# A change to a kernel

A Trainium2 kernel in Tile for eight cores. Each change is traced through the code before it is run; then its result is given, and at the end why.

## The inputs

From the reference program:

~~~python
D_MODEL = 1024
BATCH = 1
SEQ = 2048
DEPTH = 1
D_MIX = D_MODEL
D_LRU = D_MIX // 2
LRU_HEADS = 8
LRU_HEAD_DIM = D_LRU // LRU_HEADS
LRU_CONV = 4
LRU_C = 8.0
D_POOL = D_MIX - D_LRU
POOL_WINDOWS = (2, 4, 8, 16)
POOL_GROUPS = len(POOL_WINDOWS)
POOL_GROUP_DIM = D_POOL // POOL_GROUPS
D_IN = 2 * D_LRU + D_POOL
D_FF = 3 * D_MODEL
FFN_CONV = 3
D_PLE = 256
EPS = 1e-6
kernel_name = 'hybrid_rglru_pool_block'
_drawn_inputs = setup_float32
def setup_float32(seed: int = 0) -> dict:
    key = jax.random.key(0)
    ks = jax.random.split(key, 26)
    f32 = jnp.float32
    def nrm(k, shape, fan_in):
        return jax.random.normal(k, shape, f32) * (fan_in ** -0.5)
    def gain(k, shape):
        return 1.0 + 0.05 * jax.random.normal(k, shape, f32)
    def small(k, shape):
        return 0.02 * jax.random.normal(k, shape, f32)
    a_target = jax.random.uniform(ks[9], (DEPTH, D_LRU), f32, 0.9, 0.999)
    base = a_target ** (1.0 / LRU_C)
    lam = jnp.log(base) - jnp.log1p(-base)
    return {
        'x': jax.random.normal(ks[0], (BATCH, SEQ, D_MODEL), f32),
        'p': jax.random.normal(ks[1], (DEPTH, BATCH, SEQ, D_PLE), f32),
        'g_mix': gain(ks[2], (DEPTH, D_MODEL)),
        'w_in': nrm(ks[3], (DEPTH, D_MODEL, D_IN), D_MODEL),
        'w_conv_lru': nrm(ks[4], (DEPTH, LRU_CONV, D_LRU), LRU_CONV),
        'b_conv_lru': small(ks[5], (DEPTH, D_LRU)),
        'w_a': nrm(ks[6], (DEPTH, LRU_HEADS, LRU_HEAD_DIM, LRU_HEAD_DIM), LRU_HEAD_DIM),
        'b_a': small(ks[7], (DEPTH, D_LRU)),
        'w_x': nrm(ks[8], (DEPTH, LRU_HEADS, LRU_HEAD_DIM, LRU_HEAD_DIM), LRU_HEAD_DIM),
        'b_x': small(ks[10], (DEPTH, D_LRU)),
        'lam': lam,
        'w_pool': nrm(ks[11], (DEPTH, POOL_GROUPS, POOL_GROUP_DIM, POOL_GROUP_DIM), POOL_GROUP_DIM),
        'b_pool': small(ks[12], (DEPTH, D_POOL)),
        'pool_scale': gain(ks[13], (DEPTH, D_POOL)),
        'w_out': nrm(ks[14], (DEPTH, D_MIX, D_MODEL), D_MIX),
        'g_ffn': gain(ks[15], (DEPTH, D_MODEL)),
        'w_up': nrm(ks[16], (DEPTH, D_MODEL, 2 * D_FF), D_MODEL),
        'w_conv_ffn': nrm(ks[17], (DEPTH, FFN_CONV, 2 * D_FF), FFN_CONV),
        'b_conv_ffn': small(ks[18], (DEPTH, 2 * D_FF)),
        'w_down': nrm(ks[19], (DEPTH, D_FF, D_MODEL), D_FF),
        'g_ple': gain(ks[20], (DEPTH, D_MODEL)),
        'w_ple_gate': nrm(ks[21], (DEPTH, D_MODEL, D_MODEL), D_MODEL),
        'b_ple_gate': small(ks[22], (DEPTH, D_MODEL)),
        'w_ple_proj': nrm(ks[23], (DEPTH, D_PLE, D_MODEL), D_PLE),
        'g_final': gain(ks[24], (D_MODEL,)),
    }
def setup_float32(seed=0):
    import zlib
    import numpy as np
    out = dict(_drawn_inputs(seed))
    spreads = {}
    factors = {'b_a': 36.713,
     'b_x': 28.019,
     'b_pool': 4.837,
     'b_conv_ffn': 4.577,
     'g_ple': 8.0,
     'b_ple_gate': 47.963}
    for name, (base, spread) in spreads.items():
        noise = np.random.default_rng([zlib.crc32(name.encode()), seed]).standard_normal(out[name].shape)
        drawn = base * np.exp(spread * noise) if base else spread * noise
        out[name] = __import__('jax').numpy.asarray(drawn.astype(out[name].dtype))
    for name, factor in factors.items():
        out[name] = (out[name] * factor).astype(out[name].dtype)
    return out
def setup_inputs():
    return {k: jnp.asarray(v).astype(jnp.bfloat16) for k, v in setup_float32(0).items()}
~~~

## The kernel

This version passes the check below. Parts that the changes do not touch are left out, as marked.

~~~python
from contextlib import ExitStack
import numpy as np
from concourse import bass, mybir
from concourse.libnrt import (PhysicalAddress, get_dma_mask_from_physical,
                              logical_to_physical_core_id)
from concourse.masks import make_identity
AF = mybir.ActivationFunctionType
ALU = mybir.AluOpType
F32 = mybir.dt.float32
BF16 = mybir.dt.bfloat16
ET = mybir.EngineType
AX = mybir.AxisListType
ALL = ("core_a", "core_b", "hbm")
P = 128
D = 1024
T = 256
HF = 2
J = T + HF
HX = 18
NX = T + HX
W = 512
KD = D // P
FF = 3072
NP = FF // P
EPS = 1e-6
GROUPS = [list(range(8))]
WINDOWS = (2, 4, 8, 16)
def input_shard_spec():
    return {"p": (None, None, ALL, None)}
def _core_tables():
    t = np.zeros((8, 64 + 64 + 80), np.float32)
    for c in range(8):
        t[c, 0] = 1.0 if c > 0 else 0.0
        m = np.array([1.0 if r < c else 0.0 for r in range(8)], np.float32)
        t[c, 8:40] = np.tile(m, 4)
        later = 1.0 - m
        later[0] = 0.0
        t[c, 40:72] = np.tile(later, 4)
        m[0] = 0.0
        t[c, 152:184] = np.tile(m, 4)
        for g, w in enumerate(WINDOWS):
            for j in range(HX):
                tok = c * T - HF + j
                t[c, 80 + g * HX + j] = w / min(max(tok, 0) + 1, w)
    return t
def kernel(tc, ins, outs):
    nc = tc.nc
# ... lines 48 to 56 left out
    NT = tab_np.shape[1]
    tab_d = nc.inline_tensor(tab_np, name="core_tab")
    with ExitStack() as es:
        cst = es.enter_context(tc.sbuf_pool(name="cst", bufs=1))
        wp = es.enter_context(tc.sbuf_pool(name="wp", bufs=7))
        wd = es.enter_context(tc.sbuf_pool(name="wd", bufs=6))
        es.enter_context(tc.manual_schedule(engines={ET.PE, ET.SP}))
        ps = es.enter_context(tc.psum_pool(name="ps", bufs=8))
        front = ExitStack()
        front.enter_context(tc.manual_schedule(engines={ET.Activation, ET.DVE, ET.Pool}))
        def bank(name, dt=F32):
            return ps.tile([P, W if dt == F32 else 2 * W], dt, name=name, tag="bk")
        def wchunk(src2d, c, name, parts=1, hold=False):
            t = wp.tile([P, KD, W], BF16, name=name, tag="w")
            if hold:
                gate_loads(t)
            n = W // parts
            for h in range(parts):
                nc.sync.dma_start(
                    out=t[:, :, h * n:(h + 1) * n],
                    in_=src2d[:, c * W + h * n:c * W + (h + 1) * n].rearrange("(k p) f -> p k f", p=P))
            return t
        xo = cst.tile([P, 2, D], BF16, name="xo")
        xh = cst.tile([P, D], BF16, name="xh")
        tab = cst.tile([P, NT], F32, name="tab")
        wab = cst.tile([P, 2, 4, P], BF16, name="wab")
        stA = cst.tile([P, P], BF16, name="stA")
        stB = cst.tile([P, P], BF16, name="stB")
        warm = cst.tile([P, W], BF16, name="warm")
        eps = cst.tile([P, 1], F32, name="eps")
        dve.memset(eps[:], EPS)
        nc.scalar.preload_act_table_set("natural_log_exp_and_others")
        dve.memset(warm[:], 0.0)
        dve.memset(stA[:], 0.0)
        dve.memset(xh[:], 0.0)
        dve.memset(wab[:], 0.0)
        ident = cst.tile([P, P], BF16, name="ident")
        make_identity(nc, ident[:])
        every = cst.tile([P, 8, 8], F32, name="every")
        exch = ExitStack()
        xcc = exch.enter_context(tc.collective(replica_groups=GROUPS, shared_outs=[every[:]], sems=1))
        for a in range(2):
            nc.sync.dma_start(out=xo[:, a, :], in_=x[0, bass.ds(pid * T + a * P, P), :])
        hoff = (pid_act + 7) % 8 * T + (T - HX)
        nc.scalar.dma_start(out=xh[:HX], in_=x[0, bass.ds(hoff, HX), :])
        w_in = ins["w_in"][0]
        nc.sync.dma_start(
            out=tab[:], in_=tab_d[bass.ds(pid, 1), :].partition_broadcast(P))
        def rows_of(names, t):
            r, at = 0, {}
            for k, eng in names:
                ap = ins[k][0]
                ap = ap.rearrange("k c -> (k c)") if len(ap.shape) == 2 else ap
                m = ap.shape[0] // P
                eng.dma_start(out=t[r:r + m, :], in_=ap.rearrange("(r c) -> r c", c=P))
                at[k] = r
                r += m
            return at, r
        stL = cst.tile([12, P], BF16, name="stL")
        nc.scalar.dma_start(out=stL[0:4], in_=ins["lam"][0].rearrange("(r c) -> r c", c=P))
        nc.scalar.dma_start(out=stL[4:12], in_=ins["g_mix"][0].rearrange("(r c) -> r c", c=P))
        atA, nA = rows_of((("w_conv_lru", nc.sync), ("b_conv_lru", pool),
                           ("b_a", pool), ("b_x", pool)), stA)
        w_lru = wchunk(w_in, 0, "w_lru", 2)
        for q, nm in enumerate(("w_a", "w_x")):
            wv = ins[nm][0].rearrange("(c two) i j -> two i c j", two=2)
            for h in range(2):
                pool.dma_start(out=wab[h * 64:(h + 1) * 64, q, :, h * 64:(h + 1) * 64], in_=wv[h])
        mhalf = cst.tile([P, 5], F32, name="mhalf")
        dve.memset(mhalf[:, :1], -0.5)
        dve.memset(mhalf[:, 1:], -1.0)
        mean1 = cst.tile([P, P], BF16, name="mean1")
        dve.memset(mean1[:], 1.0 / D)
        wps = bank("wps")
        for i in range(8):
            mm(wps[:], warm[:, :P], warm[:], start=True, stop=True)
        w_pl = wchunk(w_in, 2, "w_pl")
        atB, nB = rows_of([(k, nc.sync) for k in ("b_pool", "pool_scale", "g_ffn", "g_ple")], stB)
        wpool = cst.tile([P, 4, P], BF16, name="wpool")
        nc.sync.dma_start(out=wpool[:], in_=ins["w_pool"][0].rearrange("g c d -> c g d"))
        stf = cst.tile([96, 2, P], BF16, name="stf")
        wcf = ins["w_conv_ffn"][0].rearrange("k (r c) -> (k r) c", c=P)
        nc.sync.dma_start(out=stf[0:96, 0, :], in_=wcf[0:96])
        nc.sync.dma_start(out=stf[0:48, 1, :], in_=wcf[96:144])
        nc.sync.dma_start(out=stf[48:96, 1, :], in_=ins["b_conv_ffn"][0].rearrange("(r c) -> r c", c=P))
        w_gt = wchunk(w_in, 1, "w_gt")
        w_out = [wchunk(ins["w_out"][0], c, f"w_out{c}") for c in (0, 1)]
        ptok = cst.tile([P, 2, 256], BF16, name="ptok")
        wproj = cst.tile([P, 2, D], BF16, name="wproj")
        def transpose_cols(src, n, name):
            pst = bank("pst", BF16)
            nc.tensor.transpose(pst[:, :n], src, ident[:n, :n])
            t = cst.tile([P, n], F32, name=name)
            dve.tensor_copy(t[:], pst[:, :n])
            return t
        mxs = ExitStack()
        mx = mxs.enter_context(tc.sbuf_pool(name="mx", bufs=1))
        stat = cst.tile([P, 8], F32, name="stat")
        sm = cst.tile([P, 24, 4], F32, name="sm")
        ab, e, d2, s, s2, q, sp, s4 = (sm[:, i, :] for i in range(8))
        junk = mx.tile([P, D], BF16, name="junk", tag="j1")
        junk2 = mx.tile([P, D], BF16, name="junk2", tag="j2")
        rst = cst.tile([P, 4], F32, name="rst")
        dgr = mx.tile([P, 3, P], BF16, name="dgr")
# ... lines 161 to 163 left out
        dve.scalar_tensor_tensor(junk2[:, X1:], xo[:, 1, X1:], 1.0 / D, xo[:, 1, X1:], ALU.mult, ALU.mult,
                                 accum_out=stat[:, 3:4])
        dve.tensor_scalar(stat[:, 4:5], stat[:, 3:4], EPS, None, ALU.add)
        for i in range(4):
            mm(wps[:], warm[:, :P], warm[:], start=True, stop=True)
        lamT = transpose_cols(stL[:], 12, "lamT")
        for i in range(4):
            mm(wps[:], warm[:, :P], warm[:], start=True, stop=True)
        lam = lamT[:, 0:4]
        dve.tensor_scalar(sp, lam, -1.0, 0.0, ALU.mult, ALU.max)
        act(junk[:], xo[:, 0, :], AF.Square, scale=1.0 / 32, accum_out=stat[:, 0:1])
        act(junk[:, :X1], xo[:, 1, :X1], AF.Square, scale=1.0 / 32, accum_out=stat[:, 2:3])
        act(rst[:, 0:2], stat[:, 0:2], AF.Ln, bias=eps[:])
        act(rst[:, 2:3], stat[:, 2:3], AF.Ln, bias=stat[:, 4:5])
        act(rst[:, 0:2], rst[:, 0:2], AF.Exp, scale=-0.5)
        act(rst[:, 2:3], rst[:, 2:3], AF.Exp, scale=-0.5)
        act(ab, lam, AF.Abs)
        act(e, ab, AF.Exp, scale=-1.0)
        dve.tensor_scalar(dgr[:, 0, :], ident[:], rst[:, 0:1], None, ALU.mult)
        dve.tensor_scalar(dgr[:, 2, :HX], ident[:, :HX], rst[:, 1:2], tab[:, 0:1], ALU.mult, ALU.mult)
        dve.tensor_scalar(dgr[:, 1, :], ident[:], rst[:, 2:3], None, ALU.mult)
        colA = transpose_cols(stA[:], P, "colA")
        def ca_(nm, i=0, n=1):
            return colA[:, atA[nm] + i:atA[nm] + i + n]
        uT = mx.tile([P, KD, NX], BF16, name="uT", tag="uT")
        pts = [bank("ptr") for _ in range(KD)]
        def first_rows(k):
            mm(pts[k][:, HX:HX + P], xo[:, 0, k * P:(k + 1) * P], dgr[:, 0, :], start=True, stop=True,
               skip_group_check=True)
        for k in range(KD - 1):
            first_rows(k)
        for k in range(KD):
            pt_ = pts[k]
            if k == KD - 1:
                first_rows(k)
            sl = slice(k * P, (k + 1) * P)
            mm(pt_[:, HX + P:NX], xo[:, 1, sl], dgr[:, 1, :], start=False, stop=True, skip_group_check=True)
            mm(pt_[:, 0:HX], xh[:, sl], dgr[:, 2, :HX], start=False, stop=True, skip_group_check=True)
            if k % 2 == 0:
                dve.tensor_scalar(uT[:, k, :], pt_[:, :NX], lamT[:, 4 + k:5 + k], None, ALU.mult)
            else:
                act(uT[:, k, :], pt_[:, :NX], AF.Identity, scale=lamT[:, 4 + k:5 + k])
        nc.scalar.preload_act_table_set("exp_and_others")
        half = cst.tile([P, 28], F32, name="half")
        pool.tensor_scalar(half[:], colA[:, atA["w_conv_lru"]:atA["w_conv_lru"] + 28], 0.5, 1.0, ALU.mult, ALU.mult)
        one = 1.0
        pool.tensor_scalar(d2, e, 2.0, one, ALU.add, ALU.mult)
        pool.tensor_tensor(d2, d2, mhalf[:, 1:5], ALU.pow)
        pool.tensor_tensor(s, e, d2, ALU.mult)
        pool.tensor_tensor(s2, s, s, ALU.mult)
        pool.tensor_scalar(q, s2, 1.0 / 13, 1.0 / 11, ALU.mult, ALU.add)
        for c_ in (9, 7, 5, 3, 1):
            pool.tensor_tensor(q, q, s2, ALU.mult)
            pool.tensor_scalar(q, q, 1.0 / c_, one, ALU.add, ALU.mult)
        pool.tensor_tensor(q, q, s, ALU.mult)
        pool.tensor_scalar(q, q, 2.0, one, ALU.mult, ALU.mult)
        pool.tensor_tensor(sp, q, sp, ALU.add)
        pool.tensor_scalar(s4, sp, 4.0, one, ALU.mult, ALU.mult)
        def hc(nm, i):
            o = atA[nm] - atA["w_conv_lru"] + i
            return half[:, o:o + 1]
        def inproj(w, c, lo, name, z=None, ks=range(KD)):
            z = z or bank(name)
            for k in ks:
                mm(z[:, :NX - lo], w[:, k, c * P:(c + 1) * P], uT[:, k, lo:],
                   start=(k == 0), stop=(k == KD - 1))
            return z
        LZ = HX - HF - 3
        NL = NX - LZ
        NZ = NX - 1
        xc = mx.tile([P, 4, J], F32, name="xc")
        xcb = mx.tile([P, 4, J], BF16, name="xcb")
        tg = mx.tile([P, 4, 2, J], F32, name="tg")
        vv = mx.tile([P, 4, J], F32, name="vv")
        vs = mx.tile([P, 4], F32, name="vs")
        av = mx.tile([P, 4, J], F32, name="av")
        a2 = mx.tile([P, 4, J], F32, name="a2")
        tt = mx.tile([P, 4, J], F32, name="tt", tag="tt")
        hh = mx.tile([P, 4, J], F32, name="hh")
        pp = xc
        zp = mx.tile([P, 4, NZ], BF16, name="zp")
        yT = mx.tile([P, KD, J], BF16, name="yT")
        mine = mx.tile([P, 4, 2], F32, name="mine")
        zero = mx.tile([P, J], F32, name="zero")
        wpa = cst.tile([P, 3, 4, P], BF16, name="wpa")
        pool.memset(zero[:], 0.0)
        def conv_act(c, z):
            if c == 0:
                dve.tensor_scalar(xc[:, c, :], z[:, 3:3 + J], hc("w_conv_lru", 12 + c), hc("b_conv_lru", c),
                                  ALU.mult, ALU.add)
                return
            act(xc[:, c, :], z[:, 3:3 + J], AF.Identity, scale=hc("w_conv_lru", 12 + c),
                bias=hc("b_conv_lru", c))
        def conv(*steps):
            for c, k in steps:
                dve.scalar_tensor_tensor(xcb[:, c, :] if k == 2 else xc[:, c, :], zs[c][:, k:k + J],
                                         hc("w_conv_lru", 4 * k + c), xc[:, c, :], ALU.mult, ALU.add)
        def mask_xc(pr):
            m = pr_(xcb, pr)[:, :, 0:HF]
            dve.tensor_scalar(m, m, tab[:, 0:1], None, ALU.mult)
        def gate(c):
            for q_, nm in enumerate(("b_a", "b_x")):
                g = bank("g")
                mm(g[:, :J], wab[:, q_, c, :], xcb[:, c, :], start=True, stop=True)
                act(tg[:, c, q_, :], g[:, :J], AF.Tanh, bias=hc(nm, c))
        def vcol(c):
            dve.scalar_tensor_tensor(vv[:, c, :], tg[:, c, 0, :], 1.0, s4[:, c:c + 1].to_broadcast([P, J]),
                                     ALU.add, ALU.mult, accum_out=vs[:, c:c + 1])
        def pr_(t, pr):
            return t[:, 2 * pr:2 * pr + 2, :]
        def gx(pr):
            return tg[:, 2 * pr:2 * pr + 2, 1, :]
        def pool_in(g, z=None):
            if z is None:
                z = inproj(w_pl, g, 1, "zp")
            if g == 3:
                return z
            act(zp[:, g, :], z[:, :NZ], AF.Identity)
        l1 = mx.tile([P, 4, NZ], BF16, name="l1", tag="l1")
        l2 = mx.tile([P, 3, NZ], BF16, name="l2", tag="l2")
        def pool_sums(g):
            pool.tensor_tensor(l1[:, g, 1:], zp[:, g, 1:], zp[:, g, :NZ - 1], ALU.add)
            if g:
                pool.tensor_tensor(l2[:, g - 1, 3:], l1[:, g, 3:], l1[:, g, 1:NZ - 2], ALU.add)
        def p_scan(c):
            dve.tensor_tensor_scan(pp[:, c, :], av[:, c, :], zero[:], 1.0, ALU.mult, ALU.add)
        zs = [inproj(w_lru, c, LZ, "zl") for c in range(4)]
        for g, w in enumerate(WINDOWS):
            pool.tensor_scalar(wpa[:, 0, g, :], wpool[:, g, :], 1.0 / w, 1.0, ALU.mult, ALU.mult)
            pool.tensor_scalar(wpa[:, 1, g, :], wpool[:, g, :], -1.0, 1.0, ALU.mult, ALU.mult)
        for c in range(3):
            conv_act(c, zs[c])
        conv((0, 0), (0, 1), (1, 0), (0, 2), (1, 1))
        gate(0)
        conv((2, 0), (1, 2), (2, 1))
        conv_act(3, zs[3])
        pool_in(0)
        vcol(0)
        gate(1)
        conv((3, 0), (2, 2), (3, 1))
        vcol(1)
        conv((3, 2),)
        mask_xc(0)
        pool_in(1)
        pool_sums(0)
        pool_sums(1)
        z2 = inproj(w_pl, 2, 1, "zp", None, range(5))
        gate(2)
        inproj(w_pl, 2, 1, "zp", z2, range(5, KD))
        gate(3)
        act(pr_(tt, 0), pr_(vv, 0), AF.Tanh)
        act(pr_(a2, 0), pr_(vv, 0), AF.Exp, scale=-2.0)
        dve.scalar_tensor_tensor(gx(0), gx(0), 1.0, pr_(xcb, 0), ALU.add, ALU.mult)
        vcol(2)
        pst = bank("pst", BF16)
        nc.tensor.transpose(pst[:, 192:192 + nB], stB[:nB], ident[:nB, :nB])
        for i in range(2):
            nc.tensor.transpose(pst[:, 96 * i:96 * i + 96], stf[:, i, :], ident[:96, :96])
        cols = cst.tile([P, 192 + nB], F32, name="cols")
        dve.tensor_copy(cols[:], pst[:, :192 + nB])
        colB = cols[:, 192:192 + nB]
        def cb_(nm, i=0, n=1):
            return colB[:, atB[nm] + i:atB[nm] + i + n]
        bps = sm[:, 12, :]
        vcol(3)
        dve.tensor_copy(zp[:, 2, :], z2[:, :NZ])
        zp3 = pool_in(3)
        mask_xc(1)
        act(pr_(tt, 1), pr_(vv, 1), AF.Tanh)
        act(pr_(a2, 1), pr_(vv, 1), AF.Exp, scale=-2.0)
        dve.tensor_tensor(vs[:], vs[:], vv[:, :, T], ALU.subtract)
        dve.scalar_tensor_tensor(gx(1), gx(1), 1.0, pr_(xcb, 1), ALU.add, ALU.mult)
        dve.tensor_tensor(vs[:], vs[:], vv[:, :, T + 1], ALU.subtract)
        dve.scalar_tensor_tensor(pr_(tt, 0), pr_(a2, 0), 1.0, pr_(tt, 0), ALU.add, ALU.mult)
        dve.tensor_copy(zp[:, 3, :], zp3[:, :NZ])
        dve.scalar_tensor_tensor(pr_(tt, 1), pr_(a2, 1), 1.0, pr_(tt, 1), ALU.add, ALU.mult)
        act(pr_(av, 0), pr_(vv, 0), AF.Exp, scale=-1.0)
        NS = NZ - J + HX
        o = NZ - J
        l3 = mx.tile([P, NS], F32, name="l3", tag="j2")
        lw = mx.tile([P, 2, NZ], BF16, name="lw", tag="j1")
        sbc = mx.tile([P, 4, HX], BF16, name="sbc")
        def small(g, src):
            pool.tensor_tensor(sbc[:, g, :], src[:, o:NS], tab[:, 80 + g * HX:80 + (g + 1) * HX], ALU.mult)
        def third(g, dst):
            pool.tensor_tensor(dst[:, 7:], l2[:, g - 1, 7:], l2[:, g - 1, 3:NZ - 4], ALU.add)
        small(0, l1[:, 0])
        small(1, l2[:, 0])
        pool.tensor_tensor(bps, cb_("b_pool", 0, 4), cb_("pool_scale", 0, 4), ALU.mult)
        pool_sums(2)
        third(2, lw[:, 0])
        small(2, lw[:, 0])
        pool_sums(3)
        third(3, lw[:, 1])
        pool.tensor_tensor(l3[:, 15:NS], lw[:, 1, 15:NS], lw[:, 1, 7:NS - 8], ALU.add)
        small(3, l3)
        yps = [bank("yp") for _ in range(2)]
        hps = {}
        def wo(d, k):
            return w_out[d // 4][:, k, (d % 4) * P:(d % 4 + 1) * P]
        def residual(*ds_):
            for d in ds_:
                hp = hps[d]
                sl = slice(d * P, (d + 1) * P)
                mm(hp[:, 0:HF], xh[:, sl], ident[:, HX - HF:HX], start=True, stop=False,
                   skip_group_check=True)
                for a in range(2):
                    mm(hp[:, HF + a * P:HF + (a + 1) * P], xo[:, a, sl], ident[:], start=False, stop=False,
                       skip_group_check=True)
        def pool_half(ds_, ks):
            for k in ks:
                for d in ds_:
                    mm(hps[d][:, :J], wo(d, 4 + k), yT[:, 4 + k, :], start=False, stop=False,
                       skip_group_check=True)
        def pool_out(g):
            yp = yps[g % 2]
            src = (l1[:, 0], l2[:, 0], lw[:, 0], lw[:, 1])[g]
            mm(yp[:, :J], wpa[:, 1, g, :], zp[:, g, o:], start=True, stop=False, skip_group_check=True)
            for sft in range(0, WINDOWS[g], 8):
                mm(yp[:, HX:J], wpa[:, 0, g, :], src[:, o + HX - sft:NZ - sft], start=False,
                   stop=False, skip_group_check=True)
            mm(yp[:, 0:HX], wpa[:, 0, g, :], sbc[:, g, :], start=False, stop=True, skip_group_check=True)
        def pool_act(g):
            if g == 1:
                dve.tensor_scalar(yT[:, 5, :], yps[1][:, :J], cb_("pool_scale", 1), bps[:, 1:2], ALU.mult, ALU.add)
                return
            act(yT[:, 4 + g, :], yps[g % 2][:, :J], AF.Identity, scale=cb_("pool_scale", g), bias=bps[:, g:g + 1])
        gg = vv
        zg = [inproj(w_gt, c, HX - HF, "zg") for c in (0, 1)]
        pool_out(0)
        pool_out(1)
        zg += [inproj(w_gt, c, HX - HF, "zg") for c in (2, 3)]
        p_scan(0)
        p_scan(1)
        act(mine[:, :, 0], vs[:], AF.Exp, scale=-1.0)
        pool_act(0)
        act(pr_(tt, 0), pr_(tt, 0), AF.Sqrt)
        act(pr_(tt, 1), pr_(tt, 1), AF.Sqrt)
        act(pr_(av, 1), pr_(a2, 1), AF.Sqrt)
        pool_act(1)
        for pr in range(2):
            if pr == 0:
                dve.tensor_tensor(gx(pr), pr_(tt, pr), gx(pr), ALU.mult)
            for c in (2 * pr, 2 * pr + 1):
                if pr == 1:
                    pool.tensor_tensor(tg[:, c, 1, :], tt[:, c, :], tg[:, c, 1, :], ALU.mult)
                dve.tensor_tensor_scan(hh[:, c, :], av[:, c, :], tg[:, c, 1, :], 0.0, ALU.mult, ALU.add)
        dve.tensor_copy(mine[:, :, 1], hh[:, :, T - 1])
        (recv,) = xcc.sems
        xcc.remote_dma_broadcast_einops(
            every[:], mine[:].rearrange("p a b -> p (a b)"), remote_sem=recv,
            repeat="R p f -> S p R f")
        xcc.wait_inc(recv, 16, acquire=[every[:]])
        exch.close()
        for d in (0, 1):
            hps[d] = bank("hp")
        residual(0, 1)
        pool_half((0, 1), (0, 1))
        for c in range(4):
            act(gg[:, c, :], zg[c][:, :J], AF.Gelu_apprx_tanh)
        for g in (2, 3):
            pool_out(g)
            pool_act(g)
        nc.scalar.preload_act_table_set("natural_log_exp_and_others")
        def gated(c):
            dve.tensor_tensor(pp[:, c, :], pp[:, c, :], gg[:, c, :], ALU.mult)
        for c in range(4):
            pool.tensor_tensor(hh[:, c, :], hh[:, c, :], gg[:, c, :], ALU.mult)
        gated(0)
        gated(1)
        p_scan(2)
        p_scan(3)
        ca = mx.tile([P, 4, 8], F32, name="ca")
        ch = mx.tile([P, 4, 8], F32, name="ch")
        co = mx.tile([P, 4, 8], F32, name="co")
# ... lines 439 to 444 left out
        gated(2)
        dve.tensor_tensor(flat(ca[:]), flat(ca[:]), tab[:, 40:72], ALU.add)
        gated(3)
        dve.tensor_tensor_scan(flat(co[:]), flat(ca[:]), flat(ch[:]), 0.0, ALU.mult, ALU.add)
        for c in range(4):
            dve.scalar_tensor_tensor(yT[:, c, :], pp[:, c, :], co[:, c, 7:8], hh[:, c, :],
                                     ALU.mult, ALU.add)
        hT = cst.tile([P, KD, J], BF16, name="hT")
        vT = cst.tile([P, KD, J], BF16, name="vT")
        hg = cst.tile([P, KD, J], BF16, name="hg")
        sq = mx.tile([P, KD, J], BF16, name="sq", tag="dgc")
        for d in (6, 7, 2, 3, 4, 5):
            hps[d] = bank("hp")
        for ds_ in ((2, 3, 4, 5), (6, 7)):
            residual(*ds_)
            pool_half(ds_, (0, 1))
        pool_half(range(KD), (2, 3))
        def sumsq(d):
            mm(ss[:, :J], mean1[:], sq[:, d, :], start=(d == 3), stop=(d == KD - 1))
        def lru_half(d, ks):
            for k in ks:
                mm(hps[d][:, :J], wo(d, k), yT[:, k, :], start=False, stop=(k == 3), skip_group_check=True)
        for d in range(4):
            lru_half(d, (0, 1))
        for d in range(KD):
            hp = hps[d]
            lru_half(d, (2, 3) if d < 4 else range(4))
            if d >= 6:
                act(hT[:, d, :], hp[:, :J], AF.Identity)
            act(sq[:, d, :], hp[:, :J], AF.Square)
            if d in (1, 3, 5):
                pool.tensor_tensor(sq[:, d, :], sq[:, d, :], sq[:, d - 1, :], ALU.add)
                act(hT[:, d, :], hp[:, :J], AF.Identity)
            elif d < 6:
                dve.tensor_copy(hT[:, d, :], hp[:, :J])
            if d == 5:
                dve.tensor_tensor(sq[:, 3, :], sq[:, 3, :], sq[:, 1, :], ALU.add)
            if d >= 1:
                e_ = pool if d - 1 in (0, 2) else dve
                e_.tensor_scalar(hg[:, d - 1, :], hT[:, d - 1, :], cb_("g_ffn", d - 1), 1.0, ALU.mult, ALU.mult)
        dve.tensor_scalar(hg[:, 7, :], hT[:, 7, :], cb_("g_ffn", 7), 1.0, ALU.mult, ALU.mult)
        dve.tensor_tensor(sq[:, 7, :], sq[:, 7, :], sq[:, 6, :], ALU.add)
        dve.tensor_scalar(hg[:, :, 0:HF], hg[:, :, 0:HF], tab[:, 0:1], None, ALU.mult)
        acc = {}
        ss = bank("ss")
        def h1_rows(a, ds_):
            for d in ds_:
                mm(acc[a][d // 4][:, (d % 4) * P:(d % 4 + 1) * P],
                   hT[:, d, HF + a * P:HF + (a + 1) * P], ident[:],
                   start=(d % 4 == 0), stop=False, skip_group_check=True)
        for a in range(2):
            acc[a] = [bank("acc"), bank("acc")]
            h1_rows(a, range(7))
        for d in (3, 5):
# ... lines 499 to 502 left out
        rf = mx.tile([P, J], F32, name="rf")
        rs = cst.tile([P, J], BF16, name="rs")
        act(rf[:], ss[:, :J], AF.Ln, bias=eps[:])
        act(rs[:], rf[:], AF.Exp, scale=-0.5)
        nc.scalar.preload_act_table(AF.Gelu_apprx_tanh)
        front.close()
        def tap(k, i):
            r = k * 48 + i
            return cols[:, r:r + 1]
        def fbias(i):
            return cols[:, 144 + i:145 + i]
        mxs.close()
        fp = es.enter_context(tc.sbuf_pool(name="fp", bufs=1, reuse_waits="tile"))
        hF = fp.tile([P, NP, T], BF16, name="hF")
        w_up, w_down = ins["w_up"][0], ins["w_down"][0]
        bg_bc = cst.tile([P, D], BF16, name="bg_bc")
        gf_bc = cst.tile([P, D], BF16, name="gf_bc")
        def gate_loads(t):
            dve.tensor_copy(t[:, 0, 0:8], every[:, 0, :])
        def down(a, i, lo, n):
            mm(acc[a][lo // W][:, lo % W:lo % W + n], hF[:, i, a * P:(a + 1) * P],
               wdn[i // 4][:, i % 4, lo:lo + n], start=False, stop=(i == NP - 1), skip_group_check=True)
        wdn, wple, og = [], [], []
        pT = fp.tile([P, 2, T], BF16, name="pT")
        proj = cst.tile([P, 2, D], BF16, name="proj")
        def proj_part(j):
            if j == 0:
                ptb = bank("ptb", BF16)
                for k in range(2):
                    for a in range(2):
                        nc.tensor.transpose(ptb[:, k * T + a * P:k * T + (a + 1) * P],
                                            ptok[:, a, k * P:(k + 1) * P], ident[:])
                dve.tensor_copy(pT[:].rearrange("p k t -> p (k t)"), ptb[:, :2 * T])
                return
            a, n = (j - 1) // 2, (j - 1) % 2
            pj = bank("pj")
            for k in range(2):
                mm(pj[:], pT[:, k, a * P:(a + 1) * P], wproj[:, k, n * W:(n + 1) * W],
                   start=(k == 0), stop=(k == 1))
            act(proj[:, a, n * W:(n + 1) * W], pj[:], AF.Identity, scale=0.5)
        LAG = 3
        for i in range(NP):
            if i % 4 == 0:
                wg = wchunk(w_up, i // 4, "wg")
                wv_ = wchunk(w_up, 6 + i // 4, "wv", hold=(i == 0))
                t = wd.tile([P, 4, D], BF16, name="wdn", tag="wdn")
                nc.sync.dma_start(out=t[:], in_=w_down[i * P:(i + 4) * P, :].rearrange(
                    "(k p) f -> p k f", p=P))
                wdn.append(t)
                if i == 0:
                    nc.sync.dma_start(out=ptok[:], in_=ins["p"][0, 0].rearrange("(a q) c -> q a c", q=P))
# ... lines 554 to 556 left out
            for half, w in enumerate((wg, wv_)):
                u = bank("u")
                for k in range(KD):
                    mm(u[:, :J], w[:, k, cs], (vT if i > 1 else hg)[:, k, :], start=(k == 0), stop=(k == KD - 1))
                if i <= 1:
                    us = fp.tile([P, J], F32, name="us", tag="us", bufs=2)
                    dve.tensor_tensor(us[:], u[:, :J], rs[:], ALU.mult)
                    u = us
                if i == 0 and half:
                    for d in range(KD):
                        (dve if d < 4 else pool).tensor_tensor(vT[:, d, :], hg[:, d, :], rs[:], ALU.mult)
                ti = half * NP + i
                t = fp.tile([P, T], F32, name="t", tag=f"t{half}", bufs=3)
# ... lines 570 to 587 left out
        for s_ in range(4):
            og.append(wp.tile([P, KD, W], BF16, name=f"og{s_}", tag="w"))
        st2 = fp.tile([P, 2, 16], F32, name="st2")
# ... lines 591 to 593 left out
        pool.memset(st2[:, :, 4:5], EPS)
        def total(a, lo, n, dst):
            t = st2[:, a, dst:dst + 1]
            dve.tensor_reduce(t, st2[:, a, lo:lo + n + 1], AX.X, ALU.add)
            pool.tensor_tensor(st2[:, a, dst + 1:dst + 2], t, mhalf[:, 0:1], ALU.pow)
        def gate_norm(a, n):
            total(a, 0, n, 10)
        def gate_diag(a):
            dg = fp.tile([P, P], BF16, name="dg", tag="dg", bufs=2)
            dve.tensor_scalar(dg[:], ident[:], st2[:, a, 10:11], st2[:, a, 11:12], ALU.mult, ALU.mult)
            ple[a, "dg"] = dg
        def ple_part(a, j, lo, n):
            if a not in ple:
                hb = fp.tile([P, D], BF16, name="hb", tag="hb", bufs=2)
                jk = fp.tile([P, W], BF16, name="jk", tag="jk", bufs=2)
                qT = fp.tile([P, D], BF16, name="qT", tag="qT", bufs=2)
# ... lines 610 to 618 left out
        def ple_tr(a, lo, n):
            hb, jk, qT, qps = ple[a]
            for k in range(lo // P, (lo + n) // P):
                nc.tensor.transpose(qps[:, k * P:(k + 1) * P], hb[:, k * P:(k + 1) * P], ident[:])
            dve.tensor_copy(qT[:, lo:lo + n], qps[:, lo:lo + n])
        def ple_mm(a, ks, lo, n):
            qT = ple[a][2]
            if (a, "gp", lo) not in ple:
                ple[a, "gp", lo] = bank("gp")
            for k in ks:
                mm(ple[a, "gp", lo][:, :n], qT[:, k * P:(k + 1) * P], wple[lo // W][:, k, lo % W:lo % W + n],
                   start=(k == 0), stop=(k == KD - 1), skip_group_check=True)
        def ple_bias(a, lo, n):
            mm(ple[a, "gp", lo][:, :n], ple[a, "dg"][:], bg_bc[:, lo:lo + n], start=False, stop=True,
               skip_group_check=True)
        def cols_of(t, lo, n):
            return t[lo // W][:, lo % W:lo % W + n]
        def ple_tanh(a, lo, n):
            lt = fp.tile([P, W], BF16, name="lt", tag="lt", bufs=4)
            ple[a, "lt", lo] = lt
            act(lt[:, :n], ple[a, "gp", lo][:, :n], AF.Tanh, scale=st2[:, a, 11:12])
        def ple_tanh_dve(a, lo, n, parts=1):
            lg = fp.tile([P, W], F32, name="lg", tag="lg", bufs=2)
            ple[a, "lt", lo] = lt = fp.tile([P, W], BF16, name="lt", tag="lt", bufs=4)
            for h in range(parts):
                sl = slice(h * n // parts, (h + 1) * n // parts)
                dve.scalar_tensor_tensor(lg[:, sl], ple[a, "gp", lo][:, sl], st2[:, a, 11:12],
                                         bg_bc[:, lo + sl.start:lo + sl.stop], ALU.mult, ALU.add)
                act(lt[:, sl], lg[:, sl], AF.Tanh)
        def ple_add(a, lo, n):
            lt = ple[a, "lt", lo]
            dve.scalar_tensor_tensor(lt[:, :n], lt[:, :n], 1.0, proj[:, a, lo:lo + n], ALU.add, ALU.mult)
        def ple_mul(a, lo, n, off=0):
            lt = ple[a, "lt", lo][:, off:off + n]
            dve.tensor_tensor(lt, lt, proj[:, a, lo + off:lo + off + n], ALU.mult)
        def ple_proj(a, lo, n):
            mm(cols_of(acc[a], lo, n), ident[:], proj[:, a, lo:lo + n], start=False, stop=False,
               skip_group_check=True)
        def ple_acc(a, lo, n):
            lt = ple[a, "lt", lo]
            mm(cols_of(acc[a], lo, n), ident[:], lt[:, :n], start=False, stop=True, skip_group_check=True)
        def ple_acc_dve(a, lo, n):
            h2 = fp.tile([P, W], F32, name="h2", tag="h2", bufs=2)
            ple[a, "h2", lo] = h2
            dve.tensor_tensor(h2[:, :n], cols_of(acc[a], lo, n), ple[a, "lt", lo][:, :n], ALU.add)
        def ple_sq(a, j, lo, n):
            jk = fp.tile([P, W], BF16, name="jq", tag="jq", bufs=2)
            src = ple[a, "h2", lo][:, :n] if (a, "h2", lo) in ple else cols_of(acc[a], lo, n)
            act(jk[:, :n], src, AF.Square, scale=1.0 / 32, accum_out=st2[:, a, 5 + j:6 + j])
        def scaled(a):
            ple[a, "hf"] = hf = fp.tile([P, W], F32, name="hf", tag="hf", bufs=1)
            dve.tensor_tensor(hf[:], acc[a][0][:], gf_bc[:, :W], ALU.mult)
        def finish(a, cc):
            r = st2[:, a, 13:14]
            H = W // 2
            if not a:
                fo = [fp.tile([P, W], BF16, name="fo", tag="fo", bufs=4) for _ in range(2)]
# ... lines 676 to 680 left out
            fo = [fp.tile([P, H], BF16, name=f"fq{n}") for n in range(2)]
            fo.append(fp.tile([P, W], BF16, name="fo", tag="fo", bufs=4))
            for n in range(2):
                dve.tensor_scalar(fo[n][:], ple[a, "hf"][:, n * H:(n + 1) * H], r, None, ALU.mult)
            fs = fp.tile([P, W], BF16, name="fs", tag="fs", bufs=1)
# ... lines 686 to 708 left out
        def slot(a, p0, np_, lo, n):
            return og[2 * a + lo // W][p0:p0 + np_, :, lo % W:lo % W + n]
        with tc.collective(replica_groups=GROUPS, shared_outs=[t[:] for t in og], sems=10) as cc:
# ... lines 712 to 749 left out
            with tc.manual_schedule(engines={ET.Activation, ET.DVE, ET.Pool}):
                N1 = 384
                L = W + N1
# ... lines 753 to 780 left out
~~~

## The check

Each version is built for the chip and then run in the instruction-level simulator with its race detector on. The run must end, and the outputs must be finite and agree with the reference within bounds. A version can fail by a data race, a semaphore race, a deadlock, NaN or inf, wrong values, a read of memory that it has not written, or a refusal by the build. The simulator fills memory that was never written with NaN and refuses most reads of bytes that still belong to an earlier tile. Tile gives a tile its slot at its first write; tiles of one tag take their slots in the order in which the code first writes them, while other ready work may be reordered; a deadlock over slots is found when the kernel is built.

## Change 1, to the kernel above

~~~diff
--- before.py
+++ after.py
@@ -130,7 +130,7 @@
         wps = bank("wps")
         for i in range(8):
             mm(wps[:], warm[:, :P], warm[:], start=True, stop=True)
-        w_pl = wchunk(w_in, 2, "w_pl")
+        w_gt = wchunk(w_in, 1, "w_gt")
         atB, nB = rows_of([(k, nc.sync) for k in ("b_pool", "pool_scale", "g_ffn", "g_ple")], stB)
         wpool = cst.tile([P, 4, P], BF16, name="wpool")
         nc.sync.dma_start(out=wpool[:], in_=ins["w_pool"][0].rearrange("g c d -> c g d"))
@@ -139,7 +139,7 @@
         nc.sync.dma_start(out=stf[0:96, 0, :], in_=wcf[0:96])
         nc.sync.dma_start(out=stf[0:48, 1, :], in_=wcf[96:144])
         nc.sync.dma_start(out=stf[48:96, 1, :], in_=ins["b_conv_ffn"][0].rearrange("(r c) -> r c", c=P))
-        w_gt = wchunk(w_in, 1, "w_gt")
+        w_pl = wchunk(w_in, 2, "w_pl")
         w_out = [wchunk(ins["w_out"][0], c, f"w_out{c}") for c in (0, 1)]
         ptok = cst.tile([P, 2, 256], BF16, name="ptok")
         wproj = cst.tile([P, 2, D], BF16, name="wproj")
@@ -203,7 +203,7 @@
                 dve.tensor_scalar(uT[:, k, :], pt_[:, :NX], lamT[:, 4 + k:5 + k], None, ALU.mult)
             else:
                 act(uT[:, k, :], pt_[:, :NX], AF.Identity, scale=lamT[:, 4 + k:5 + k])
-        nc.scalar.preload_act_table_set("exp_and_others")
+        nc.scalar.preload_act_table(AF.Gelu_apprx_tanh)
         half = cst.tile([P, 28], F32, name="half")
         pool.tensor_scalar(half[:], colA[:, atA["w_conv_lru"]:atA["w_conv_lru"] + 28], 0.5, 1.0, ALU.mult, ALU.mult)
         one = 1.0
@@ -273,46 +273,54 @@
             return t[:, 2 * pr:2 * pr + 2, :]
         def gx(pr):
             return tg[:, 2 * pr:2 * pr + 2, 1, :]
-        def pool_in(g, z=None):
-            if z is None:
-                z = inproj(w_pl, g, 1, "zp")
-            if g == 3:
-                return z
-            act(zp[:, g, :], z[:, :NZ], AF.Identity)
+        def pool_in(g):
+            zp_ps[g] = inproj(w_pl, g, 1, "zp")
+        def pool_copy(g, on_dve=False):
+            if on_dve:
+                dve.tensor_copy(zp[:, g, :], zp_ps[g][:, :NZ])
+            else:
+                act(zp[:, g, :], zp_ps[g][:, :NZ], AF.Identity)
+        zp_ps = {}
         l1 = mx.tile([P, 4, NZ], BF16, name="l1", tag="l1")
         l2 = mx.tile([P, 3, NZ], BF16, name="l2", tag="l2")
-        def pool_sums(g):
-            pool.tensor_tensor(l1[:, g, 1:], zp[:, g, 1:], zp[:, g, :NZ - 1], ALU.add)
-            if g:
-                pool.tensor_tensor(l2[:, g - 1, 3:], l1[:, g, 3:], l1[:, g, 1:NZ - 2], ALU.add)
+        def pair_sum(g, e_):
+            e_.tensor_tensor(l1[:, g, 1:], zp[:, g, 1:], zp[:, g, :NZ - 1], ALU.add)
+        def four_sum(g, e_):
+            e_.tensor_tensor(l2[:, g - 1, 3:], l1[:, g, 3:], l1[:, g, 1:NZ - 2], ALU.add)
         def p_scan(c):
             dve.tensor_tensor_scan(pp[:, c, :], av[:, c, :], zero[:], 1.0, ALU.mult, ALU.add)
         zs = [inproj(w_lru, c, LZ, "zl") for c in range(4)]
         for g, w in enumerate(WINDOWS):
             pool.tensor_scalar(wpa[:, 0, g, :], wpool[:, g, :], 1.0 / w, 1.0, ALU.mult, ALU.mult)
             pool.tensor_scalar(wpa[:, 1, g, :], wpool[:, g, :], -1.0, 1.0, ALU.mult, ALU.mult)
+        gg = wd.tile([P, 4, D], BF16, name="gg", tag="wdn")[:, :, :J]
+        zg = {}
+        def gate_in(c, ks=range(KD)):
+            zg[c] = inproj(w_gt, c, HX - HF, "zg", zg.get(c), ks)
+        def gate_gelu(c):
+            act(gg[:, c, :], zg[c][:, :J], AF.Gelu_apprx_tanh)
         for c in range(3):
             conv_act(c, zs[c])
         conv((0, 0), (0, 1), (1, 0), (0, 2), (1, 1))
         gate(0)
         conv((2, 0), (1, 2), (2, 1))
         conv_act(3, zs[3])
-        pool_in(0)
+        gate_in(0)
         vcol(0)
         gate(1)
         conv((3, 0), (2, 2), (3, 1))
+        gate_gelu(0)
         vcol(1)
         conv((3, 2),)
         mask_xc(0)
-        pool_in(1)
-        pool_sums(0)
-        pool_sums(1)
-        z2 = inproj(w_pl, 2, 1, "zp", None, range(5))
+        gate_in(1)
+        gate_in(2, range(5))
         gate(2)
-        inproj(w_pl, 2, 1, "zp", z2, range(5, KD))
+        gate_in(2, range(5, KD))
         gate(3)
         act(pr_(tt, 0), pr_(vv, 0), AF.Tanh)
-        act(pr_(a2, 0), pr_(vv, 0), AF.Exp, scale=-2.0)
+        gate_gelu(1)
+        gate_gelu(2)
         dve.scalar_tensor_tensor(gx(0), gx(0), 1.0, pr_(xcb, 0), ALU.add, ALU.mult)
         vcol(2)
         pst = bank("pst", BF16)
@@ -325,19 +333,29 @@
         def cb_(nm, i=0, n=1):
             return colB[:, atB[nm] + i:atB[nm] + i + n]
         bps = sm[:, 12, :]
+        pool.tensor_tensor(bps, cb_("b_pool", 0, 4), cb_("pool_scale", 0, 4), ALU.mult)
         vcol(3)
-        dve.tensor_copy(zp[:, 2, :], z2[:, :NZ])
-        zp3 = pool_in(3)
+        gate_in(3)
+        gate_gelu(3)
+        act(pr_(tt, 1), pr_(vv, 1), AF.Tanh)
+        nc.scalar.preload_act_table_set("natural_log_exp_and_others")
+        for g in range(4):
+            pool_in(g)
         mask_xc(1)
-        act(pr_(tt, 1), pr_(vv, 1), AF.Tanh)
-        act(pr_(a2, 1), pr_(vv, 1), AF.Exp, scale=-2.0)
         dve.tensor_tensor(vs[:], vs[:], vv[:, :, T], ALU.subtract)
         dve.scalar_tensor_tensor(gx(1), gx(1), 1.0, pr_(xcb, 1), ALU.add, ALU.mult)
         dve.tensor_tensor(vs[:], vs[:], vv[:, :, T + 1], ALU.subtract)
+        pool_copy(0, True)
+        pair_sum(0, dve)
+        act(pr_(a2, 0), pr_(vv, 0), AF.Exp, scale=-2.0)
+        act(pr_(a2, 1), pr_(vv, 1), AF.Exp, scale=-2.0)
+        act(pr_(av, 0), pr_(vv, 0), AF.Exp, scale=-1.0)
+        pool_copy(1, True)
         dve.scalar_tensor_tensor(pr_(tt, 0), pr_(a2, 0), 1.0, pr_(tt, 0), ALU.add, ALU.mult)
-        dve.tensor_copy(zp[:, 3, :], zp3[:, :NZ])
+        pair_sum(1, dve)
+        four_sum(1, dve)
         dve.scalar_tensor_tensor(pr_(tt, 1), pr_(a2, 1), 1.0, pr_(tt, 1), ALU.add, ALU.mult)
-        act(pr_(av, 0), pr_(vv, 0), AF.Exp, scale=-1.0)
+        pool_copy(2, True)
         NS = NZ - J + HX
         o = NZ - J
         l3 = mx.tile([P, NS], F32, name="l3", tag="j2")
@@ -345,16 +363,17 @@
         sbc = mx.tile([P, 4, HX], BF16, name="sbc")
         def small(g, src):
             pool.tensor_tensor(sbc[:, g, :], src[:, o:NS], tab[:, 80 + g * HX:80 + (g + 1) * HX], ALU.mult)
-        def third(g, dst):
-            pool.tensor_tensor(dst[:, 7:], l2[:, g - 1, 7:], l2[:, g - 1, 3:NZ - 4], ALU.add)
+        def eight_sum(g, lo, hi):
+            pool.tensor_tensor(lw[:, g - 2, lo:hi], l2[:, g - 1, lo:hi], l2[:, g - 1, lo - 4:hi - 4], ALU.add)
         small(0, l1[:, 0])
         small(1, l2[:, 0])
-        pool.tensor_tensor(bps, cb_("b_pool", 0, 4), cb_("pool_scale", 0, 4), ALU.mult)
-        pool_sums(2)
-        third(2, lw[:, 0])
+        pair_sum(2, pool)
+        four_sum(2, pool)
+        eight_sum(2, o, NS)
         small(2, lw[:, 0])
-        pool_sums(3)
-        third(3, lw[:, 1])
+        pair_sum(3, pool)
+        four_sum(3, pool)
+        eight_sum(3, 7, NZ)
         pool.tensor_tensor(l3[:, 15:NS], lw[:, 1, 15:NS], lw[:, 1, 7:NS - 8], ALU.add)
         small(3, l3)
         yps = [bank("yp") for _ in range(2)]
@@ -363,7 +382,7 @@
             return w_out[d // 4][:, k, (d % 4) * P:(d % 4 + 1) * P]
         def residual(*ds_):
             for d in ds_:
-                hp = hps[d]
+                hp = hps[d] = bank("hp")
                 sl = slice(d * P, (d + 1) * P)
                 mm(hp[:, 0:HF], xh[:, sl], ident[:, HX - HF:HX], start=True, stop=False,
                    skip_group_check=True)
@@ -377,37 +396,35 @@
                        skip_group_check=True)
         def pool_out(g):
             yp = yps[g % 2]
-            src = (l1[:, 0], l2[:, 0], lw[:, 0], lw[:, 1])[g]
+            src, step = ((l1[:, 0], 2), (l2[:, 0], 4), (l2[:, 1], 4), (lw[:, 1], 8))[g]
             mm(yp[:, :J], wpa[:, 1, g, :], zp[:, g, o:], start=True, stop=False, skip_group_check=True)
-            for sft in range(0, WINDOWS[g], 8):
+            for sft in range(0, WINDOWS[g], step):
                 mm(yp[:, HX:J], wpa[:, 0, g, :], src[:, o + HX - sft:NZ - sft], start=False,
                    stop=False, skip_group_check=True)
             mm(yp[:, 0:HX], wpa[:, 0, g, :], sbc[:, g, :], start=False, stop=True, skip_group_check=True)
         def pool_act(g):
-            if g == 1:
-                dve.tensor_scalar(yT[:, 5, :], yps[1][:, :J], cb_("pool_scale", 1), bps[:, 1:2], ALU.mult, ALU.add)
-                return
             act(yT[:, 4 + g, :], yps[g % 2][:, :J], AF.Identity, scale=cb_("pool_scale", g), bias=bps[:, g:g + 1])
-        gg = vv
-        zg = [inproj(w_gt, c, HX - HF, "zg") for c in (0, 1)]
+        tiny = cst.tile([P, 1], F32, name="tiny")
+        pool.memset(tiny[:], 1e-30)
+        def root(pr):
+            act(pr_(tt, pr), pr_(tt, pr), AF.Ln, bias=tiny[:])
+            act(pr_(tt, pr), pr_(tt, pr), AF.Exp, scale=0.5)
+        def h_scan(c):
+            dve.tensor_tensor_scan(hh[:, c, :], av[:, c, :], tg[:, c, 1, :], 0.0, ALU.mult, ALU.add)
+        root(0)
+        pool_copy(3)
         pool_out(0)
-        pool_out(1)
-        zg += [inproj(w_gt, c, HX - HF, "zg") for c in (2, 3)]
+        pool_act(0)
         p_scan(0)
-        p_scan(1)
+        dve.tensor_tensor(gx(0), pr_(tt, 0), gx(0), ALU.mult)
+        root(1)
+        h_scan(0)
+        h_scan(1)
+        act(pr_(av, 1), pr_(vv, 1), AF.Exp, scale=-1.0)
         act(mine[:, :, 0], vs[:], AF.Exp, scale=-1.0)
-        pool_act(0)
-        act(pr_(tt, 0), pr_(tt, 0), AF.Sqrt)
-        act(pr_(tt, 1), pr_(tt, 1), AF.Sqrt)
-        act(pr_(av, 1), pr_(a2, 1), AF.Sqrt)
-        pool_act(1)
-        for pr in range(2):
-            if pr == 0:
-                dve.tensor_tensor(gx(pr), pr_(tt, pr), gx(pr), ALU.mult)
-            for c in (2 * pr, 2 * pr + 1):
-                if pr == 1:
-                    pool.tensor_tensor(tg[:, c, 1, :], tt[:, c, :], tg[:, c, 1, :], ALU.mult)
-                dve.tensor_tensor_scan(hh[:, c, :], av[:, c, :], tg[:, c, 1, :], 0.0, ALU.mult, ALU.add)
+        dve.tensor_tensor(gx(1), pr_(tt, 1), gx(1), ALU.mult)
+        h_scan(2)
+        h_scan(3)
         dve.tensor_copy(mine[:, :, 1], hh[:, :, T - 1])
         (recv,) = xcc.sems
         xcc.remote_dma_broadcast_einops(
@@ -415,20 +432,21 @@
             repeat="R p f -> S p R f")
         xcc.wait_inc(recv, 16, acquire=[every[:]])
         exch.close()
-        for d in (0, 1):
-            hps[d] = bank("hp")
-        residual(0, 1)
-        pool_half((0, 1), (0, 1))
-        for c in range(4):
-            act(gg[:, c, :], zg[c][:, :J], AF.Gelu_apprx_tanh)
-        for g in (2, 3):
+        residual(0, 1, 2, 3, 4)
+        pool_half(range(5), (0,))
+        residual(5)
+        pool_half((5,), (0,))
+        for g in (1, 2, 3):
             pool_out(g)
             pool_act(g)
-        nc.scalar.preload_act_table_set("natural_log_exp_and_others")
+            pool_half(range(6), (g,))
+        residual(6, 7)
+        pool_half((6, 7), range(4))
         def gated(c):
             dve.tensor_tensor(pp[:, c, :], pp[:, c, :], gg[:, c, :], ALU.mult)
         for c in range(4):
             pool.tensor_tensor(hh[:, c, :], hh[:, c, :], gg[:, c, :], ALU.mult)
+        p_scan(1)
         gated(0)
         gated(1)
         p_scan(2)
@@ -453,12 +471,6 @@
         vT = cst.tile([P, KD, J], BF16, name="vT")
         hg = cst.tile([P, KD, J], BF16, name="hg")
         sq = mx.tile([P, KD, J], BF16, name="sq", tag="dgc")
-        for d in (6, 7, 2, 3, 4, 5):
-            hps[d] = bank("hp")
-        for ds_ in ((2, 3, 4, 5), (6, 7)):
-            residual(*ds_)
-            pool_half(ds_, (0, 1))
-        pool_half(range(KD), (2, 3))
         def sumsq(d):
             mm(ss[:, :J], mean1[:], sq[:, d, :], start=(d == 3), stop=(d == KD - 1))
         def lru_half(d, ks):
~~~

### Trace

1. The diff, in its order.
 - Loads: `w_gt` and `w_pl` swap places in tag "w"; sources are unchanged.
 - `preload_act_table_set("exp_and_others")` becomes a Gelu preload.
 - `pool_in` now only fills `zp_ps[g]` (a PSUM bank); `pool_copy` writes `zp[:, g]`; `pool_sums` splits into `pair_sum` (`l1`) and `four_sum` (`l2`).
 - `gg` becomes a BF16 tile of `wd`, tag "wdn"; `gate_in`/`gate_gelu` move forward.
 - `bps`, the Tanh, Exp and `mask_xc(1)` instructions are reordered; copies 0 and 1 go to DVE.
 - `third` becomes `eight_sum(g, lo, hi)`; `pool_out` takes a step per group.
 - `residual` allocates its own bank; `root` replaces Sqrt by Ln and Exp; `pool_copy(3)` follows `root(0)`; `h_scan` is added.
 - `residual`/`pool_half` are regrouped; `p_scan(1)` moves; the later allocation block of `hps` is removed.

2. Tag "w", 7 slots. First writes are now `w_lru`, `w_gt`, `w_pl`, `w_out0`, `w_out1`: five tiles, as many as before, with `wg` and `wv` filling slots six and seven. `w_gt` is read by `gate_in`, `w_pl` by `pool_in`; each is named where it is loaded. This closes.

3. Tag "wdn", 6 slots. `gg` takes one slot at `gate_gelu(0)`; five `wdn` tiles fill the rest, and the sixth (i = 20) needs the slot of `gg`. The last reads of `gg` are `gated(3)` and the four Pool multiplies, all traced in the front, before the i = 20 load. No cycle. `gg` is [P, 4, 258] within [P, 4, 1024], and `gate_in` produces NX − 16 = 274 − 16 = 258 columns. All of `gg` is written by four `gate_gelu` calls before its first read.

4. PSUM tag "bk", 8 banks: does a later release block PE? Counting live tiles in program order: four `zl`, with two `g` (read at once inside `gate`) and `zg0`, at most seven. At `gate(3)`: `zg1`, `zg2` and two `g`, the `zl` tiles having been read by `conv((3, 2),)`. Then four `zp` tiles. Then `yps[0]`, `hps` 0 to 5, and `yps[1]` make exactly eight, once all `zp` are copied. `residual(6, 7)` takes the two `yps` banks, last read by `pool_act(2)` and `pool_act(3)` earlier in the code. No cycle by slots.

5. Sums by index. NZ = 273, o = 15, NS = 33. `eight_sum(2, 15, 33)` writes `lw[:, 0, 15:33]` from `l2[:, 1, 15:33]` and `l2[:, 1, 11:29]`; `l2` is valid from 3. `small(2, lw[:, 0])` reads 15:33, exactly those. `pool_out(2)` reads `l2[:, 1]` with shifts 0 and 4, lowest column 29: two four-sums make the window of 8. Group 3 reads `lw[:, 1]` at shifts 0 and 8, lowest column 25, written from 7. Indices agree.

6. Who writes `zp[:, g]` before each pair sum? `pool_in` no longer writes `zp`; only `pool_copy` does. For g = 0: `pool_copy(0, True)`, then `pair_sum(0, dve)`; in order. For g = 1: `pool_copy(1, True)`, then `pair_sum(1, dve)`; in order. For g = 2: `pool_copy(2, True)`, then `pair_sum(2, pool)`; in order, with a dependency from DVE to Pool.

7. For g = 3, the code has `pair_sum(3, pool)`, `four_sum(3, pool)`, `eight_sum(3, 7, NZ)`, the `l3` sum and `small(3, l3)`, then the definitions down to `h_scan`, then `root(0)`, and only then `pool_copy(3)`. Is there an earlier write of `zp[:, 3, :]`? The old `dve.tensor_copy(zp[:, 3, :], zp3[:, :NZ])` is removed, and the call loop `for g in range(4): pool_in(g)` only fills PSUM. No other printed line writes that row, and the hunks between `pool_copy(2, True)` and `pool_copy(3)` leave out only lines printed in the kernel, none of which writes it.

8. Could the dependency tracking put the copy first? Dependencies follow the traced accesses: the read by `pair_sum(3, pool)` is traced first, so `pool_copy(3)` becomes a write after a read and waits for the sum. Front engines are also under `manual_schedule`, so nothing reverses the order. `zp` is one allocation of a bufs=1 pool with its own default tag, so those bytes hold no earlier `zp`. `pair_sum(3)` thus reads columns 0 to 272 of a row never written, on every schedule. There is no hang: Pool does not wait for ACT here.

9. Consequence: the unwritten row reads as NaN, flows through `l1[:, 3]`, `l2[:, 2]`, `lw[:, 1]`, `l3` and `sbc[:, 3]`, into `yps[1]` at `pool_out(3)`, `yT[:, 7]`, and all `hps`. The later `pool_copy(3)` only repairs the direct `zp[:, 3, o:]` operand.

10. Remaining places. `root`: `tt` holds tanh(v)(1 + exp(−2v)) = 1 − exp(−2v), with v ≥ 0, so Ln sees at least 1e-30 and the result is the same square root; `tiny` is set before use. `av` for pair 1 is now exp(−v), equal to the old Sqrt of `a2`; `vv` is no longer overwritten by `gg`. The Trainium skill's ScalarE page says the back end places a table load before any activation that needs one, so the changed preloads do not decide values.

11. `pool_half` coverage: d 0 to 5 receive k = 0, then 1, 2, 3; d = 6, 7 receive range(4). Each `residual` starts its bank with `start=True` before any half; the Trainium skill's PSUM page says that clears the bits of the whole bank in the written quadrants, so the following matmuls overwrite and then add. `p_scan(1)` precedes `gated(1)`. Lines 439 to 444 are left out and not needed.

12. Weighing: slots, shapes, roots and accumulations close. The certain fault is step 7, met on Pool in the front, before any output exists: a read of `zp[:, 3]` before its only write. NaN is its consequence, so the forecast names the unwritten read, with NaN as the alternative naming.

Verdict before the run: it reads memory that it has not written, or goes out of bounds (chance of passing: 3 in 100).

### Result

The version read memory that it had not written, or went out of bounds.

~~~text
concourse.bass_interp.WorkerFailure: Worker process crashed during simulation: 1 (exit code 1), 2 (exit code 1), 3 (exit code 1), 4 (exit code 1), 5 (exit code 1), 6 (exit code 1), 7 (exit code 1), 8 (exit code 1)
Worker 1 raised RuntimeError: Attempt to read data for sbuf tensor zp_301 (id: 47) accessed memory that's uninitialized
(The other workers' errors are in this exception's `raised`, and on stderr.)
~~~

## Trying a fix

Step 7 found this fault. The message's `zp_301` is the `zp` tile, whose row 3 `pair_sum(3, pool)` reads before `pool_copy(3)`. The copy must also precede `root(0)`: that waits for Pool's `tiny` memset, queued behind the sum, so a later ACT copy would deadlock.

~~~diff
--- before.py
+++ after.py
@@ -357,4 +357,5 @@
         dve.scalar_tensor_tensor(pr_(tt, 1), pr_(a2, 1), 1.0, pr_(tt, 1), ALU.add, ALU.mult)
         pool_copy(2, True)
+        pool_copy(3)
         NS = NZ - J + HX
         o = NZ - J
@@ -413,5 +414,4 @@
             dve.tensor_tensor_scan(hh[:, c, :], av[:, c, :], tg[:, c, 1, :], 0.0, ALU.mult, ALU.add)
         root(0)
-        pool_copy(3)
         pool_out(0)
         pool_act(0)
~~~

ACT now copies row 3 straight after the pair-0 `av` Exp, waiting only for PE's `pool_in(3)`, and the Pool sum waits for that copy. The bank is released earlier than before and no tile is added. The remaining risk is a second fault hidden by the first, such as a bank cycle or the accuracy of the Ln and Exp root; recounting finds neither. Chance of passing: 86 in 100.

The patched version passed the check.

The pass confirms that filling row 3 before its sum cures the fault; on a chip the patched version was not run. "The copy must also precede `root(0)`" is false: traced as memset, `root(0)`, copy, sum, nothing waits in a circle, so "a later ACT copy would deadlock" is false. With the copy traced behind the sum, the sum does not wait for it, and the fault is the unwritten read again, not a deadlock. The patch gives up only `root(0)` ahead of the copy; rows 0, 1 and 2 need no mending.

## Why change 1 failed

A read must follow its write in traced order. The rule comes from the code and the message: dependencies follow the traced accesses, so a copy traced after a read is ordered behind it and cannot feed it.

Before the change, `dve.tensor_copy(zp[:, 3, :], zp3[:, :NZ])` stood ahead of `pool_sums(3)` and protected the sum.

A chip would be harmed (not run): the sum would use whatever lay in SBUF. It is a missing value, not an objection of the checker.

The trace in hindsight. The forecast before the run was right. Step 7 decided it by following `pool_copy(3)` to its only call; step 8 rightly excluded a reordering.

Step 4 holds: "`yps[0]`, `hps` 0 to 5, and `yps[1]` make exactly eight" is the right total, and "`residual(6, 7)` takes the two `yps` banks" is sound, since both are last read by then. Step 3's "five `wdn` tiles fill the rest" stands: with `gg` they fill six slots, and the sixth of the six loads, at i = 0, 4, 8, 12, 16, 20, reuses one.

Step 10 says "with v ≥ 0" without showing it; it follows from the code, where `vcol` multiplies 1 + tanh by `s4`, four times a softplus. Step 9 did not happen in this run in one point: no NaN flowed onward, because the simulator stopped at the read itself. The pass of the patched version agrees with the trace on slots, sums and roots, in the simulator.

To carry over. When a change moves writes or reads of a buffer, as when it splits a fused produce-and-copy helper, find for each index the calls that write what is read and check that they are traced before that index's first reader.
